# A change to a kernel

A Trainium2 kernel in raw Bass. Each change is traced through the code before it is run; then its result is given, and at the end why.

## The inputs

From the reference program:

~~~python
D_MODEL = 2048
BATCH = 1
SEQ = 256
DEPTH = 1
PLE_DIM = 256
MIX_WIDTH = D_MODEL
HG_KEY = 128
HG_VAL = 128
HG_WIDTH = MIX_WIDTH // 2
HG_HEADS = HG_WIDTH // HG_KEY
ATT_HEAD_DIM = 128
ATT_WIDTH = MIX_WIDTH - HG_WIDTH
ATT_HEADS = ATT_WIDTH // ATT_HEAD_DIM
DILATED_BRANCHES = ((128, 1), (512, 4), (2048, 16))
ATT_BLOCK = 128
CHUNK = 64
D_FF = 5632
CONV_WIDTH = 3
EPS = 1e-6
IN_SIZES = (HG_WIDTH, HG_WIDTH, HG_WIDTH, HG_WIDTH, ATT_WIDTH, ATT_WIDTH, ATT_WIDTH)
IN_COLS = sum(IN_SIZES)
MEM_LEN = 256
HEAD_DIM = 128
N_CONV_GROUPS = 4
CONV_W = N_CONV_GROUPS * HEAD_DIM
CONV_K = 31
N_FOX_HEADS = 8
FOX_W = N_FOX_HEADS * HEAD_DIM
N_MEM_HEADS = 4
MEM_W = N_MEM_HEADS * HEAD_DIM
MIX_W = CONV_W + FOX_W + MEM_W
Q_BLOCK = 128
FORGET_BIAS_INIT = 2.0
D_IN = 3 * CONV_W + 4 * FOX_W + N_FOX_HEADS + 2 * MEM_W
_drawn_inputs = setup_inputs
def setup_inputs(seed=0):
    out = dict(first_inputs(seed))
    for name, value in second_inputs(seed + 1).items():
        if name != "x":
            out[name + "_2"] = value
    return out
def setup_inputs(seed=0):
    import zlib
    import numpy as np
    out = dict(_drawn_inputs(seed))
    spreads = {}
    factors = {'conv_b': 3.489,
     'mem_2': 3.391,
     'norm_g_2': 4.972,
     'mem_norm_g_2': 8.0,
     'b_f_2': 64.0,
     'conv_b_2': 39.043,
     'conv_ln_g_2': 42.152,
     'conv_ln_b_2': 171.871,
     'w_mem_kv_2': 3.228}
    for name, (base, spread) in spreads.items():
        noise = np.random.default_rng([zlib.crc32(name.encode()), seed]).standard_normal(out[name].shape)
        drawn = base * np.exp(spread * noise) if base else spread * noise
        out[name] = __import__('jax').numpy.asarray(drawn.astype(out[name].dtype))
    for name, factor in factors.items():
        out[name] = (out[name] * factor).astype(out[name].dtype)
    return out
~~~

## The kernel

This version passes the check below. Parts that the changes do not touch are left out, as marked.

~~~python
from contextlib import ExitStack
import numpy as np
import concourse.bass as bass
from concourse import mybir
F32 = mybir.dt.float32
F32R = mybir.dt.float32r
BF16 = mybir.dt.bfloat16
U8 = mybir.dt.uint8
ALU = mybir.AluOpType
ACT = mybir.ActivationFunctionType
AX_X = mybir.AxisListType.X
P = 128
T = 256
# ... lines 14 to 24 left out
EPS = 1e-6
SCALE = float(P) ** -0.5
LEVELS = 8
# ... lines 28 to 40 left out
G_FOX, U_FOX = 258, 208
# ... lines 42 to 47 left out
def _vector_columns():
    at = 0
    for name, n in (("lb", HEADS), ("hgrn_norm", HEADS), ("ln_mix_post", KT), ("ln_ffn_pre", KT),
# ... lines 51 to 57 left out
class Chain:
    def __init__(self, eng, sem):
        self.eng, self.sem, self.base, self.j = eng, sem, 0, 0
    def link(self, ins):
        self.j += 1
        ins.then_inc(self.sem, 1)
        self.eng.wait_ge(self.sem, self.base + self.j)
    def enter(self, i, per):
        self.start, self.per = self.base + self.j, per
        self.base, self.j = self.start + i * per, 0
# ... lines 68 to 70 left out
def build(nc, a, out):
    with ExitStack() as ctx:
        def sem(name):
            return ctx.enter_context(nc.semaphore(name))
# ... lines 75 to 93 left out
        ones = sb("ones", [P, P])
# ... lines 95 to 104 left out
        lmask = sb("lmask", [P, LEVELS, 2 * P], U8)
        mult = sb("mult", [P, 3 * P], BF16)
# ... lines 107 to 112 left out
        act_a = sb("act_a", [P, KT, 2 * T], F32R)
# ... lines 114 to 122 left out
        lmask_in = over("lmask_in", big_at, 80 * KB, [P, LEVELS, 2 * P], BF16)
# ... lines 124 to 139 left out
        lev_in = work1("lev_in", [P, LEVELS, T])
# ... lines 141 to 152 left out
        eg = work0("eg", [P, T])
        on1 = work0("on1", [P, T])
        osq = work0("osq", [P, T])
        osb = work0("osb", [P, T])
        var = work0("var", [P, T])
# ... lines 158 to 206 left out
        cpos = work2("cpos", [FOX_ROWS, T // 2])[:, :].bitcast(BF16)
        cneg = work2("cneg", [FOX_ROWS, T // 2])[:, :].bitcast(BF16)
        cpart = [work2(f"cpart{n}", [FOX_ROWS, T // 2])[:, :].bitcast(BF16) for n in range(2)]
        sq4 = work2("sq4", [P, 2, T])
        sq3 = sq4[:, 0, :]
        y_parts = (slice(0, 4), slice(4, 8), slice(8, 10), slice(10, 12), slice(12, 14), slice(14, 16))
        out_parts = (slice(0, 4), slice(4, 8), slice(8, 12), slice(12, 14), slice(14, 16))
        h4 = over("h4", a_at, 0, [P, KT, T])
        o_out = over("o_out", a_at, 16 * KB, [P, KT, T])
        assert at[0] <= nc.sbuf_top, at[0] - nc.sbuf_top
        ps = ctx.enter_context(nc.psum_tensor("ps", [P, 2, 2 * T], F32))
        ps_lev = ctx.enter_context(nc.psum_tensor("ps_lev", [P, 2, 2, T], F32))
        ps_sc = ctx.enter_context(nc.psum_tensor("ps_sc", [P, 2 * T], F32))
        ps_t = ctx.enter_context(nc.psum_tensor("ps_t", [P, 2 * T], F32))
# ... lines 221 to 227 stand in the diff
        whole_outputs = [ps_lev[:, 0, 0, :], ps_lev[:, 1, 0, :], ps_sc[:, 0:T], ps_t[:, 0:T]]
        pair_banks = [*wide_banks, ps_sc[:, :], ps_t[:, :], bank_b[:, :], ps[:, 0, :], ps[:, 1, :]]
        S = {}
        def s(name):
            if name not in S:
                S[name] = sem(name)
            return S[name]
        once = {name: (kind, n + 1) for kind, names in (
            ("summed", ("x_summed", "mixed_summed", "h1_summed", "mem_summed", "y_summed", "h3_summed", "uc_summed",
                        "usq_summed", "h4_summed")),
            ("mean_square", ("uc_ms",)),
            ("normed", ("x_norm", "mixed_norm", "h1_norm", "mem_norm", "y_norm", "h3_norm", "uc_norm", "h4_norm")),
            ("squares_added", ("mem_sum", "uc_sum", "usq_sum")),
            ("vector_made", ("x_halved", "h1_halved", "wfg_ready", "z_abs", "usq_ready", "cs_ready")),
# ... lines 242 to 253 left out
        def step(name, n):
            kind, before = steps[name]
            return s(kind), n + before
# ... lines 257 to 260 left out
        def wait(eng, name, n):
            if not (isinstance(n, int) and n == 0):
                eng.wait_ge(s(name), n)
        def output_made(eng, g, o, last, before):
            eng.wait_ge(*((w_used, g + 1) if o == last else (part_made, before + o + 1)))
# ... lines 266 to 286 left out
        def column(name, i, n=1):
            return vec[:, bass.ds(V[name] + i, n)]
        @block.sync
        def _(sp):
# ... lines 291 to 312 left out
            for dst, name in ((ident, "ident"), (ones, "ones"), (mult, "mult"), (bias_att, "bias_att"),
# ... lines 314 to 347 left out
        def _(act):
            chain = Chain(act, scalar_step)
            link = chain.link
# ... lines 351 to 358 left out
            def inverse_root(t, waits, done):
                act.wait_ge(*waits)
                link(act.activation(t, t, ACT.Ln))
                act.activation(t, t, ACT.Exp, scale=-0.5).then_inc(done, 1)
# ... lines 363 to 385 left out
            norm(rstd[:, :], "x", ps_a)
            def mem_hi(tiles):
                for k in tiles:
                    split_hi(xs_mem[:, k, 0:T], mem_raw[:, k, :], "xs_mem_hi", column("mem_norm_g_2", k))
# ... lines 390 to 392 left out
            def attention_out(n):
                wait(act, "att_out", n + 1)
                act.activation(xs_mix[:, bass.ds(HEADS + n, 1), 0:T], ps_b.unsqueeze(1), ACT.Copy).then_inc(s("att_hi"), 1)
            def recurrence_out(n):
                wait(act, "o_done", n + 1)
                act.activation(xs_mix[:, bass.ds(n, 1), 0:T], osb[:, :].unsqueeze(1), ACT.Copy).then_inc(s("o_hi"), 1)
# ... lines 399 to 411 left out
            def recurrence_squared(i):
                wait(act, "hg_out", i + 1)
                act.activation(osq[:, :], ps_a, ACT.Square).then_inc(s("osq_ready"), 1)
            def first_head():
# ... lines 416 to 428 left out
                tanh(eg, hgx, "hg_lin", "hg_tanh", 0)
                turned(avtok, "av_turned", "avtok_ready", 0)
            def second_head():
# ... lines 432 to 442 left out
                attention_out(0)
# ... lines 444 to 447 left out
                recurrence_squared(0)
                mem_hi(range(12, KT))
                evac(u + 3, 0)
                hi(start, 1, 8, 6)
                evac(u + 4, 1)
                hi(start, 1, 8, 7)
                inverse_root(var[:, :], (s("var_ready"), 1), s("o_norm"))
                turned(vtok, "i_turned", "vtok_ready", 1)
                evac(u + 5, 0)
                hi(start, 1, 8, 8)
                recurrence_out(0)
                attention_exp(1)
                cross(1)
                evac(u + 6, 1)
# ... lines 462 to 490 stand in the diff
                if memory:
                    hi(start, i, 8, 9)
                tanh(eg, hgx, "hg_lin", "hg_tanh", i)
                if memory:
                    cross(i)
                turned(avtok, "av_turned", "avtok_ready", i)
# ... lines 497 to 503 stand in the diff
            second_head()
            with act.Fori(0, HEADS - 4) as n:
                chain.enter(n, 1)
                mixers_head(n + 2, n + 1)
                chain.leave(HEADS - 4)
            mixers_head(HEADS - 2, HEADS - 3, memory=False)
            mixers_head(HEADS - 1, HEADS - 2, memory=False, behind=1)
            attention_turned(HEADS - 1)
            inverse_root(var[:, :], (s("var_ready"), HEADS), s("o_norm"))
            attention_out(HEADS - 1)
            recurrence_out(HEADS - 1)
            ln_ahead()
            for j in range(4):
                act.wait_ge(w_used, U_OUT + j + 1)
# ... lines 518 to 524 left out
            norm(rstd[:, :], "mixed", ps_a)
            def split_h1(c):
                act.wait_ge(*step("h1_made", c + 1))
                for k in range(KT)[quarter(c)]:
                    split_hi(act_a[:, k, 0:T], h[:, k, :], "xs_u_hi", column("ln_ffn_pre", k))
# ... lines 530 to 545 left out
            def mlp_pairs(i, first=False, last=False):
                for q in range(2):
                    u = U_UP + 4 * i + 2 * q
                    pair = 2 * i + q
                    if first and not q:
# ... lines 551 to 557 left out
                        norm(rstd[:, :], "h1", ps_b)
# ... lines 559 to 613 left out
            norm(rstd[:, :], "y", ps_a)
# ... lines 615 to 624 left out
            def split_h3(k):
                act.wait_ge(s("h3_ready"), k + 1)
                act.activation(act_a[:, bass.ds(k, 1), 0:T], h[:, bass.ds(k, 1), :], ACT.Copy,
                               scale=column("norm_g_2", k)).then_inc(s("xs_n_hi"), 1)
# ... lines 629 to 642 left out
            for n in range(GROUPS):
# ... lines 644 to 647 left out
                if n == 0:
                    norm(rstd[:, :], "h3", ps_b)
# ... lines 650 to 664 left out
            def fox_out(n):
                wait(act, "fo_done", n + 1)
                act.activation(xs_y[:, bass.ds(GROUPS + n, 1), 0:T], fo[:, :].unsqueeze(1), ACT.Copy).then_inc(s("fo_hi"), 1)
            def tap_column(tap, k):
                return vec[:, bass.ds(V["taps"] + k * TAPS + tap, 1)]
            def first_taps():
                act.wait_ge(s("u_ready"), GROUPS)
                for k in range(GROUPS):
                    act.activation(uc[:, k, :], upad[:, k, 0:T], ACT.Identity, scale=tap_column(0, k),
                                   bias=column("conv_b_2", k)).then_inc(s("product_made"), 1)
# ... lines 675 to 681 left out
            def fox_head(i, before=None):
                u = U_FOX + 4 * i
                evac(u, 0, G_PG - U_PG)
                hi(G_FOX, i, 4, 3)
                if before is None:
                    first_taps()
                else:
                    tap_products(before, 3)
                evac(u + 1, 1, G_PG - U_PG)
                hi(G_FOX, i, 4, 4)
                if before is None:
                    tap_products(0, 1)
                else:
                    fox_turned(before)
                    tap_products(before, 4)
                evac(u + 2, 0, G_PG - U_PG)
                hi(G_FOX, i, 4, 5)
# ... lines 699 to 708 stand in the diff
                act.activation(fvtok[:, :, :], ps_b.rearrange("p (a b) -> p a b", a=2), ACT.Copy).then_inc(s("fvtok_ready"), 1)
                wait(act, "fox_max", i + 1)
                act.activation(fs[:, 0:P], fs[:, 0:P], ACT.Exp, bias=cols[:, 10:11], accum_out=cols[:, 12:13]).then_inc(s("fox_exp"), 1)
                act.activation(fs[:, P:3 * P], fs[:, P:3 * P], ACT.Exp, bias=cols[:, 11:12], accum_out=cols[:, 13:14]).then_inc(s("fox_exp"), 1)
                if before is not None:
                    tap_products(before, 6)
            fox_head(0)
            with act.Fori(0, HEADS - 1) as n:
                fox_head(n + 1, n)
            def memory_turned(n):
                act.wait_ge(s("mp_turned"), n + 1)
                act.activation(fpT[:, :], ps_t[:, :], ACT.Copy).then_inc(s("mpT_ready"), 1)
            def memory_out(n):
                act.wait_ge(s("mo_done"), n + 1)
                act.activation(xs_y[:, GROUPS + HEADS + n, 0:T], fo[:, :], ACT.Copy).then_inc(s("mo_hi"), 1)
            for n in range(MEM_HEADS):
# ... lines 725 to 728 left out
                if n == 3:
                    inverse_root(mu[:, :], event("uc_ms"), event("uc_norm")[0])
                evac(u + 1, 1, G_PG - U_PG)
                hi(G_MEM, 0, 0, 2 * n + 4)
                memory_out(n - 1) if n else fox_out(HEADS - 1)
# ... lines 734 to 740 left out
                act.activation(fvtok[:, :, :], ps_b.rearrange("p (a b) -> p a b", a=2), ACT.Copy).then_inc(s("mvtok_ready"), 1)
# ... lines 742 to 770 left out
            norm(rstd[:, :], "h4", ps_a)
        @block.vector
        def _(dve):
            chain = Chain(dve, vector_step)
            link = chain.link
# ... lines 776 to 781 left out
            def add(u, b, dst=None):
                dve.wait_ge(small_ready, u + 1)
                dve.tensor_tensor(tmp[:, b, :] if dst is None else dst, ps[:, b, 0:T], small[:, b, :],
                                  ALU.add).then_inc(out_free, 1)
            def scaled(u, b, dst, done, by=None, factor=None):
                dve.wait_ge(out_free, u + 3)
                by = rstd[:, :] if by is None else by
                if factor is None:
# ... lines 790 to 796 left out
            link(dve.memset(eps[:, :], EPS))
# ... lines 798 to 825 left out
            link(dve.tensor_tensor(ex, column("lb", 0, HEADS), column("lb", 0, HEADS), ALU.subtract))
            link(dve.tensor_scalar(ex, ex, 1.0, None, ALU.add))
            link(dve.tensor_tensor(ex, ex, ex, ALU.subtract))
            link(dve.tensor_scalar(half, ex, -0.5, 0.5, ALU.mult, ALU.add))
            link(dve.tensor_tensor(middle, ex, half, ALU.add))
            lo(G_MIX, 0, 8, 4)
            link(dve.tensor_copy(lmask[:, :, :], lmask_in[:, :, :]))
            dve.wait_ge(*event("x_summed"))
            link(dve.memset(sT[:, :], 0.0))
            dve.wait_ge(*event("x_norm"))
            def mem_lo(tiles):
                for k in tiles:
                    dve.wait_ge(*step("xs_mem_hi", k + 1))
                    dve.scalar_tensor_tensor(out=xs_mem[:, k, T:2 * T], in0=mem_raw[:, k, :],
                                             scalar=column("mem_norm_g_2", k), in1=xs_mem[:, k, 0:T].bitcast(F32),
                                             op0=ALU.mult, op1=ALU.subtract).then_inc(s("xs_mem"), 1)
            def recurrence_gain(n):
                wait(dve, "osq_ready", n + 1)
                link(dve.scalar_tensor_tensor(out=on1[:, :], in0=ps_a, scalar=column("hgrn_norm", n), in1=eg[:, :],
# ... lines 845 to 851 stand in the diff
            def attention_split(n):
                wait(dve, "att_hi", n + 1)
                dve.tensor_tensor(xs_mix[:, bass.ds(HEADS + n, 1), T:2 * T], ps_b.unsqueeze(1),
                                  xs_mix[:, bass.ds(HEADS + n, 1), 0:T].bitcast(F32), ALU.subtract).then_inc(s("att_split"), 1)
            def recurrence_normed(n):
                wait(dve, "o_norm", n + 1)
                dve.tensor_tensor(osb[:, :], on1[:, :], var[:, :], ALU.mult).then_inc(s("o_done"), 1)
            def recurrence_split(n):
                wait(dve, "o_hi", n + 1)
                dve.tensor_tensor(xs_mix[:, bass.ds(n, 1), T:2 * T], osb[:, :].unsqueeze(1),
                                  xs_mix[:, bass.ds(n, 1), 0:T].bitcast(F32), ALU.subtract).then_inc(s("mix_done"), 1)
            diag = sT[:, :].rearrange("p (c t) -> p c t", c=3)[:, 0:3:2, :]
            def place_levels(i, levels):
                for n in levels:
                    if n % 2 == 0:
                        wait(dve, "lev_ready", i * 5 + n // 2 + 1)
                    wait(dve, "lev_used", i * LEVELS + n)
                    dve.memset(dummy[:, 0:1], 0.0)
                    mask, made = lmask[:, n, :].rearrange("p (c t) -> p c t", c=2), ps_lev[:, n // 2 % 2, n % 2, :]
                    if n == 0:
                        dst, made = diag, made.rearrange("p (c t) -> p c t", c=2)
                    else:
# ... lines 874 to 876 left out
                    dve.copy_predicated(dst, mask, made).then_inc(s("lev_used"), 1)
            def decay_made(i, levels=5):
                wait(dve, "hf_tanh", i + 1)
                wait(dve, "lev_in_ready", i * LEVELS)
# ... lines 881 to 903 left out
            def gate_made(i):
                wait(dve, "hg_tanh", i + 1)
                link(dve.scalar_tensor_tensor(out=eg[:, :], in0=eg[:, :], scalar=1.0, in1=hgx[:, :],
# ... lines 907 to 935 left out
            def second_head():
# ... lines 937 to 947 left out
                place_levels(0, range(4, LEVELS))
# ... lines 949 to 952 left out
                attention_split(0)
                recurrence_gain(0)
# ... lines 955 to 958 left out
                recurrence_variance(0)
# ... lines 960 to 966 left out
                scaled(u + 5, 0, avT[:, :], "av_ready")
                recurrence_normed(0)
                place_levels(1, range(4))
                attention_max(1)
                recurrence_split(0)
                place_levels(1, range(4, LEVELS))
                add(u + 6, 1)
                scaled(u + 6, 1, hgx[:, :], "hg_lin", factor=0.5)
                lo(start, 1, 8, 9)
                attention_weights(1)
                gate_made(1)
                mem_lo(range(13, KT))
            def mixers_head(i, before, memory=True, behind=0):
                start, u = G_MIX - 2 - behind, U_MIX + i * 8 - 2 - behind
# ... lines 981 to 1015 stand in the diff
                if memory:
                    add(u + 7, 1 - behind, dst=mkv[:, bass.ds(i, 1), :].squeeze(1))
                    lo(start, i, 8, 10)
                gate_made(i)
                if not memory and not behind:
                    lo(start, i, 8, 9)
            first_head()
            second_head()
            with dve.Fori(0, HEADS - 4) as n:
                chain.enter(n, 10)
                mixers_head(n + 2, n + 1)
                chain.leave(HEADS - 4)
            mixers_head(HEADS - 2, HEADS - 3, memory=False)
            mixers_head(HEADS - 1, HEADS - 2, memory=False, behind=1)
            recurrence_gated(HEADS - 1)
            lo(G_MIX - 3, HEADS - 1, 8, 9)
            attention_split(HEADS - 1)
            recurrence_normed(HEADS - 1)
            recurrence_split(HEADS - 1)
            for j in range(4):
                dve.wait_ge(small_ready, U_OUT + j + 1)
                dve.tensor_tensor(mixed[:, j, :], out_banks[j][:, 0:T], small[:, j % 2, :], ALU.add).then_inc(out_free, 1)
                lo(G_OUT, 0, 0, j + 3)
            with dve.Fori(0, 3) as i:
                for j in range(4):
                    add(U_OUT + 4 + 4 * i + j, j % 2, dst=mixed[:, bass.ds(4 + 4 * i + j, 1), :].squeeze(1))
                    lo(G_OUT + 4, i, 4, j + 3)
# ... lines 1043 to 1049 left out
            def split_h1(c):
                for k in range(KT)[quarter(c)]:
                    dve.wait_ge(*step("xs_u_hi", k + 1))
                    dve.scalar_tensor_tensor(out=act_a[:, k, T:2 * T], in0=h[:, k, :], scalar=column("ln_ffn_pre", k),
# ... lines 1054 to 1116 left out
            with dve.Fori(0, FT // 2 - 2) as n:
                chain.enter(n, 4)
                mlp_pairs(n + 1)
                chain.leave(FT // 2 - 2)
# ... lines 1121 to 1168 left out
            def split_h3(k):
                dve.wait_ge(s("xs_n_hi"), k + 1)
                dve.scalar_tensor_tensor(out=act_a[:, bass.ds(k, 1), T:2 * T], in0=h[:, bass.ds(k, 1), :],
                                         scalar=column("norm_g_2", k), in1=act_a[:, bass.ds(k, 1), 0:T].bitcast(F32),
# ... lines 1173 to 1183 left out
            with dve.Fori(0, 3) as n:
                chain.enter(n, 4)
                gate_blocks(n + 1)
                chain.leave(3)
# ... lines 1188 to 1233 left out
            def fox_gated(n):
                wait(dve, "fo_ready", n + 1)
                dve.scalar_tensor_tensor(out=fo[:, :], in0=ps_a, scalar=0.5, in1=fge[:, :],
# ... lines 1237 to 1241 left out
            def fox_head(i, before=None):
                u = U_FOX + 4 * i
                add(u, 0)
                lo(G_FOX, i, 4, 3)
                wait(dve, "fsc_ready", i)
                scaled(u, 0, fqT[:, :], "fq_ready", factor=SCALE)
                if before is None:
                    forget_gate()
                for n, t in enumerate((cpos, cneg)):
                    dve.tensor_scalar(t, cc[:, :], fox_rows[:, bass.ds(i + n * HEADS, 1)],
                                      fox_rows[:, 2 * HEADS + n:2 * HEADS + n + 1], ALU.mult, ALU.add).then_inc(s("c_ready"), 1)
                add(u + 1, 1)
                lo(G_FOX, i, 4, 4)
                scaled(u + 1, 1, fkT[:, :], "fk2_ready")
# ... lines 1256 to 1264 stand in the diff
                link(dve.tensor_tensor(fs[:, 0:3 * P], ps_sc[:, 0:3 * P], bias_fox, ALU.add))
                link(dve.tensor_reduce(cols[:, 8:9], fs[:, 0:P], AX_X, ALU.max))
                link(dve.tensor_reduce(cols[:, 9:10], fs[:, P:3 * P], AX_X, ALU.max))
                dve.tensor_scalar(cols[:, 10:12], cols[:, 8:10], -1.0, None, ALU.mult).then_inc(s("fox_max"), 1)
                lo(G_FOX, i, 4, 6)
                wait(dve, "fox_exp", 2 * i + 2)
                link(dve.reciprocal(cols[:, 14:16], cols[:, 12:14]))
                dve.tensor_scalar(fs[:, 0:P], fs[:, 0:P], cols[:, 14:15], None, ALU.mult).then_inc(s("fp_ready"), 1)
                dve.tensor_scalar(fs[:, P:3 * P], fs[:, P:3 * P], cols[:, 15:16], None, ALU.mult).then_inc(s("fp_ready"), 1)
                if before is not None:
                    fox_split(before)
                twice_gated(fge[:, :], fgx[:, :], "fg_tanh", i + 1)
            fox_head(0)
            with dve.Fori(0, HEADS - 1) as n:
                chain.enter(n, 5)
                fox_head(n + 1, n)
                chain.leave(HEADS - 1)
            uc_mean = ps_lev[:, 0, 0, :]
            uc_square = ps_lev[:, 1, 0, :]
            by_mean = mu[:, :].unsqueeze(1).to_broadcast([P, GROUPS, T])
            def memory_gated(n):
                dve.wait_ge(s("mo_ready"), n + 1)
                dve.scalar_tensor_tensor(out=fo[:, :], in0=ps_a, scalar=0.5, in1=fge[:, :],
# ... lines 1288 to 1292 left out
            for n in range(MEM_HEADS):
                u = U_MEM + 2 * n
                if n == 3:
                    dve.wait_ge(*event("usq_summed"))
                    dve.tensor_scalar(mu[:, :], uc_square, 1.0 / (GROUPS * P), EPS, ALU.mult, ALU.add).then_inc(event("uc_ms")[0], 1)
# ... lines 1298 to 1321 left out
            for k in range(GROUPS):
                dve.tensor_scalar(uc[:, k, :], uc[:, k, :], column("conv_ln_g", k), column("conv_ln_b", k),
# ... lines 1324 to 1372 left out
            dve.scalar_tensor_tensor(out=o_out[:, KT - 1, :], in0=ps[:, 1, 0:T], scalar=column("final_g", KT - 1),
                                     in1=rstd[:, :], op0=ALU.mult, op1=ALU.mult).then_inc(s("o_ready"), 1)
        @block.gpsimd
        def _(pool):
            chain = Chain(pool, pool_step)
            link = chain.link
            def decays(i):
# ... lines 1380 to 1382 left out
                for L in range(LEVELS):
# ... lines 1384 to 1391 left out
                    if L == 0:
                        both = ones[:, :].unsqueeze(1).to_broadcast([P, 2, P])
                        link(pool.tensor_tensor(sfx[:, :].rearrange("p (a b) -> p a b", a=2), both, both, ALU.mult))
                    pool.tensor_tensor(x0, k0, s0, ALU.mult).then_inc(s("lev_in_ready"), 1)
                    if L < LEVELS - 1:
                        pool.wait_ge(s("lev_in_ready"), i * LEVELS + L + 1)
# ... lines 1398 to 1400 left out
            with pool.Fori(0, HEADS - 1) as n:
                chain.enter(n, 23)
                decays(n + 1)
                chain.leave(HEADS - 1)
            def squares_and_gain(count, tile, sq, ready, done, gain):
                link(pool.memset(acc[:, :], 0.0))
                total = acc[:, :].unsqueeze(1)
                with pool.Fori(0, count) as i:
                    chain.enter(i, 1)
# ... lines 1410 to 1412 left out
                    if gain is not None:
                        g = column(gain, i).unsqueeze(2).to_broadcast([P, 1, T])
                        pool.tensor_tensor(tile(i), tile(i), g, ALU.mult).then_inc(step(done + "_gain", 0)[0], 1)
                    pool.wait_ge(*step(done + "_acc", i + 1))
                    chain.leave(count)
# ... lines 1418 to 1434 left out
            with pool.Fori(0, KT // 2) as n:
                chain.enter(n, 4)
# ... lines 1437 to 1439 left out
                chain.leave(KT // 2)
# ... lines 1441 to 1450 left out
            pool.tensor_tensor(y[:, KT - 1, :], y[:, KT - 1, :], column("ln_ffn_post", KT - 1).to_broadcast([P, T]),
# ... lines 1452 to 1478 left out
        def _(pe):
# ... lines 1480 to 1484 left out
            def cells(slot, bank, xs, order, opens=True, closes=True, ready=None):
                for n, c in enumerate(order):
                    if ready is not None:
# ... lines 1488 to 1493 left out
            def whole(start, i, per, j, u, bank, xs, order=tuple(range(KT)), ready=None):
                await_block(start, i, per, j, u)
                cells((start + j) % NS, bank, xs, order, ready=ready).then_inc(w_used, 1)
            def column_sums(dst, srcs, waits, done):
                for n, src in enumerate(srcs):
                    pe.wait_ge(*waits(n))
                    ins = pe.matmul(dst, ones[:, :], src, start=n == 0, stop=n == len(srcs) - 1)
                ins.then_inc(event(done)[0], 1)
            def turn(dst, src, done, inc=1):
                ins = pe.transpose(dst, src, ident[:, :])
                if inc:
                    ins.then_inc(s(done), 1)
            def masked_scores(q, k, terms):
                for t, (c0, c1) in enumerate(((0, P), (P, 3 * P))):
                    rows, n = slice(t * P, t * P + P), c1 - c0
                    for m, (l, r) in enumerate(terms(rows, n)):
                        pe.matmul(ps_sc[:, c0:c1], l, r, start=m == 0, stop=False)
                    ins = pe.matmul(ps_sc[:, c0:c1], q[:, rows], k[:, 0:n], start=not terms(rows, n), stop=True)
                return ins
            def weighted(dst, v, pt):
                pe.matmul(dst, v[:, 0, :], pt[:, 0:T], start=True, stop=False)
# ... lines 1515 to 1522 stand in the diff
                for c in range(3):
                    turn(ps_t[:, c * P:(c + 1) * P], sm[:, c * P:(c + 1) * P], "p_turned", c == 2)
            def attention_out(n):
                wait(pe, "pT_ready", n + 1)
                weighted(ps_b, avtok, pT).then_inc(s("att_out"), 1)
            def levels(i, which):
                for n in which:
                    if 4 <= n < LEVELS and n % 2 == 0:
                        wait(pe, "lev_used", i * LEVELS + n - 2)
                    if n:
                        wait(pe, "lev_in_ready", i * LEVELS + n)
                    keys, queries = (kk, qq) if n == 0 else (lev_in[:, n - 1, :],) * 2
                    if n < LEVELS:
                        width = P if n == 0 else P // 2
                        for c in range(2):
                            tile = slice(c * P, c * P + P)
                            ins = pe.matmul(ps_lev[:, n // 2 % 2, n % 2, c * width:(c + 1) * width], keys[:, tile],
                                            queries[:, tile] if n == 0 else odd(queries[:, tile], 2 ** (n - 1)),
                                            start=True, stop=True)
                    else:
                        ins = pe.matmul(ps_cross, keys[:, 0:P], queries[:, P:T], start=True, stop=True)
                    if n % 2 or n == LEVELS:
                        ins.then_inc(s("lev_ready"), 1)
            def value_turned(i):
                wait(pe, "i_ready", i + 1)
                turn(ps_t[:, 0:P], iT[:, 0:P], None, 0)
                turn(ps_t[:, P:T], iT[:, P:T], "i_turned")
# ... lines 1550 to 1556 stand in the diff
                wait(pe, "ak_ready", i + 1)
                wait(pe, "att_max", i)
                masked_scores(aqT, akT, lambda rows, n: ()).then_inc(s("sc_ready"), 1)
            def attention_value_turned(i):
                wait(pe, "av_ready", i + 1)
                wait(pe, "vtok_ready", i + 1)
                turn(ps_t[:, 0:P], avT[:, 0:P], None, 0)
                turn(ps_t[:, P:T], avT[:, P:T], "av_turned")
            def recurrence_weighted(i):
                wait(pe, "lev_used", (i + 1) * LEVELS)
                wait(pe, "cross_ready", i + 1)
                weighted(ps_a, vtok, sT).then_inc(s("hg_out"), 1)
            def last_block(start, i, u, b):
                await_block(start, i, 8, 6, u + 6)
                cells((start + 6) % NS, b, act_a, range(3 * KT // 4), closes=False)
                levels(i, range(4, LEVELS + 1))
                cells((start + 6) % NS, b, act_a, range(3 * KT // 4, KT), opens=False).then_inc(w_used, 1)
            def first_head():
# ... lines 1575 to 1595 left out
                column_sums(ps_a, [acc[:, :]], lambda n: event("x_halved"), "x_summed")
                cells(3, 1, act_a, range(KT // 4, KT), opens=False).then_inc(w_used, 1)
                whole(G_MIX, 0, 8, 4, u + 4, 0, act_a)
                whole(G_MIX, 0, 8, 5, u + 5, 1, act_a)
                value_turned(0)
                whole(G_MIX, 0, 8, 6, u + 6, 0, act_a)
                attention_scores(0)
                attention_value_turned(0)
            def second_head():
                start, u = G_MIX - 1, U_MIX + 7
                whole(start, 1, 8, 0, u, 1, act_a)
                early_levels(0)
                attention_turned(0)
                whole(start, 1, 8, 1, u + 1, 0, act_a)
                attention_out(0)
                levels(0, range(4, LEVELS + 1))
                whole(start, 1, 8, 2, u + 2, 1, act_a)
                recurrence_weighted(0)
                whole(start, 1, 8, 3, u + 3, 0, act_a)
                recurrence_summed(0)
                whole(start, 1, 8, 4, u + 4, 1, act_a)
                value_turned(1)
                whole(start, 1, 8, 5, u + 5, 0, act_a)
                attention_scores(1)
# ... lines 1620 to 1636 stand in the diff
                attention_scores(i)
                if memory:
                    whole(start, i, 8, 6, u + 6, behind, act_a)
                    levels(i, range(4, LEVELS + 1))
                else:
                    last_block(start, i, u, behind)
                attention_value_turned(i)
# ... lines 1644 to 1650 stand in the diff
                mixers_head(n + 2, n + 1)
            mixers_head(HEADS - 2, HEADS - 3, memory=False)
            mixers_head(HEADS - 1, HEADS - 2, memory=False, behind=1)
            late = (HEADS - 1, 2 * HEADS - 1)
            known = [c for c in range(KT) if c not in late]
            half = len(known) // 2
            pe.wait_ge(s("mix_done"), HEADS - 1)
            await_block(G_OUT, 0, 0, 0, U_OUT)
            cells(G_OUT % NS, 0, xs_mix, known, closes=False)
            recurrence_summed(HEADS - 1)
            attention_turned(HEADS - 1)
            await_block(G_OUT, 0, 0, 1, U_OUT + 1)
            cells((G_OUT + 1) % NS, 1, xs_mix, known[:half], closes=False)
            attention_out(HEADS - 1)
# ... lines 1665 to 1672 left out
            whole(G_OUT, 0, 0, 3, U_OUT + 3, out_banks[3], xs_mix)
            with pe.Fori(0, 3) as i:
                for j in range(4):
                    whole(G_OUT + 4, i, 4, j, U_OUT + 4 + 4 * i + j, j % 2, xs_mix)
            await_block(G_FILL, 0, 0, 0, U_FILL)
            cells(G_FILL % NS, 0, xs_mem, range(KT // 2), closes=False)
            column_sums(ps_a, [acc[:, :]], lambda n: step("mixed_acc", KT), "mixed_summed")
            cells(G_FILL % NS, 0, xs_mem, range(KT // 2, KT), opens=False).then_inc(w_used, 1)
            for j in range(1, 4):
                whole(G_FILL, 0, 0, j, U_FILL + j, j % 2, xs_mem)
# ... lines 1683 to 1696 left out
            column_sums(ps_b, [acc[:, :]], lambda n: event("h1_halved"), "h1_summed")
            cells((G_UP + 3) % NS, 1, act_a, range(KT // 4, KT), opens=False).then_inc(w_used, 1)
            with pe.Fori(0, FT // 2 - 1) as i:
                for j in range(4):
                    whole(G_UP + 4, i, 4, j, U_UP + 4 + 4 * i + j, j % 2, act_a)
# ... lines 1702 to 1717 left out
            def parts(g, outs, last, per, xs, pairs_from=None):
                pe.wait_ge(w_lo, g + 1)
                for o in outs:
                    if pairs_from is None:
# ... lines 1722 to 1738 left out
            column_sums(ps_a, [acc[:, :], y_sq[:, :]], lambda n: step("y_acc", KT - 1 + n), "y_summed")
            parts(G_PE, range(4, 8), 7, 2, xs_p, 0)
            parts(G_PE + 1, range(8), 7, 2, xs_p, 8)
            def keep_clock(n):
                for _ in range(n):
                    pe.matmul(ps_sc[:, 0:P], ones[:, :], ident[:, :], start=True, stop=True)
# ... lines 1745 to 1760 left out
            for j in range(2, 4):
                whole(G_PG, 0, 0, j, U_PG + j, j % 2, xs_h)
            with pe.Fori(0, 3) as i:
                for j in range(4):
                    whole(G_PG + 4, i, 4, j, U_PG + 4 + 4 * i + j, j % 2, xs_h)
# ... lines 1766 to 1773 left out
            column_sums(ps_b, [acc[:, :]], lambda n: step("h3_acc", KT), "h3_summed")
            for j in range(2, 2 * GROUPS):
                whole(G_CONV, 0, 0, j, U_CONV + j, j % 2, act_a)
# ... lines 1777 to 1781 left out
                ins = pe.matmul(logits, wfg_lo[:, k, :], act_a[:, k, 0:T], start=False, stop=k == KT - 1)
            ins.then_inc(s("fl_ready"), 1)
            def fox_turned(n):
                wait(pe, "fp_ready", 2 * n + 2)
                for c in range(3):
                    turn(ps_t[:, c * P:(c + 1) * P], fs[:, c * P:(c + 1) * P], "fp_turned", c == 2)
            def fox_out(n):
                wait(pe, "fvtok_ready", n + 1)
                wait(pe, "fpT_ready", n + 1)
                weighted(ps_a, fvtok, fpT).then_inc(s("fo_ready"), 1)
            def fox_head(i, before=None):
                u = U_FOX + 4 * i
                whole(G_FOX, i, 4, 0, u, 0, act_a)
                whole(G_FOX, i, 4, 1, u + 1, 1, act_a)
# ... lines 1796 to 1804 stand in the diff
                wait(pe, "fox_max", i)
                masked_scores(fqT, fkT, lambda rows, n: ((cpos[:, rows], cneg[:, 0:n]),))\
                    .then_inc(s("fsc_ready"), 1)
                wait(pe, "fv_ready", i + 1)
                turn(ps_b[:, 0:P], fvT[:, 0:P], None, 0)
                turn(ps_b[:, P:T], fvT[:, P:T], "fv_turned")
            fox_head(0)
            with pe.Fori(0, HEADS - 1) as n:
                fox_head(n + 1, n)
            def memory_turned(n):
                pe.wait_ge(s("mp_ready"), 2 * n + 2)
                for t in range(2):
                    for m in range(2):
                        turn(ps_t[:, m * T + t * P:m * T + t * P + P], fs[:, t * T + m * P:t * T + m * P + P],
                             "mp_turned", t and m)
            def memory_out(n):
# ... lines 1821 to 1823 left out
                pe.matmul(ps_a, fvtok[:, 0, :], fpT[:, 0:T], start=True, stop=False)
                pe.matmul(ps_a, fvtok[:, 1, :], fpT[:, T:2 * T], start=False, stop=True).then_inc(s("mo_ready"), 1)
            pe.wait_ge(s("mkv_ready"), HEADS)
            for n in range(MEM_HEADS):
                u = U_MEM + 2 * n
                whole(G_MEM, 0, 0, 2 * n, u, 0, act_a)
                if n:
                    memory_turned(n - 1)
                    whole(G_MEM, 0, 0, 2 * n + 1, u + 1, 1, act_a)
# ... lines 1833 to 1837 left out
                memory_out(n - 1) if n else fox_out(HEADS - 1)
# ... lines 1839 to 1842 left out
                turn(ps_b[:, 0:P], mkv[:, MEM_HEADS + n, 0:P], None, 0)
                turn(ps_b[:, P:T], mkv[:, MEM_HEADS + n, P:T], "mv_turned")
                if n == 0:
                    column_sums(ps_lev[:, 0, 0, :], [sg_c[:, 2, :]], lambda n: event("uc_sum"), "uc_summed")
                if n == 2:
                    column_sums(ps_lev[:, 1, 0, :], [usq[:, 0, :]], lambda n: event("usq_sum"), "usq_summed")
            for k in range(GROUPS):
                whole(G_CG, 0, 0, k, U_CG + k, k % 2, act_a)
# ... lines 1851 to 1859 left out
            with pe.Fori(0, 3) as i:
                for j in range(4):
                    whole(G_OUT2, i, 4, j, U_OUT2 + 4 * i + j, j % 2, xs_y, order,
                          ready=None if j else lambda c: c == 0 and pe.wait_ge(s("xs_yc"), GROUPS))
            for j in range(3):
                whole(G_OUT2, 3, 4, j, U_OUT2 + 12 + j, j % 2, xs_y, order)
# ... lines 1866 to 1875 left out
            column_sums(ps_a, [acc[:, :], sq4[:, 1, :]],
                        lambda n: event("h4_last_sq") if n else step("h4_acc", KT - 1), "h4_summed")
def kernel(**inputs):
# ... lines 1879 to 1919 left out
    vec = np.concatenate([
        vector(get["lb_logits"]), vector(get["hgrn_norm"]), vector(get["ln_mix_post"]),
# ... lines 1922 to 1931 left out
    for level in range(LEVELS - 1):
# ... lines 1933 to 1935 left out
    arrays = {
# ... lines 1937 to 1939 left out
        "ident": np.eye(P, dtype=f32), "ones": np.ones((P, P), f32), "mult": tiles(count).astype(b16),
# ... lines 1941 to 1953 left out
~~~

## The check

Each version is built for the chip and then run in the instruction-level simulator with its race detector on. The run must end, and the outputs must be finite and agree with the reference within bounds. A version can fail by a data race, a semaphore race, a deadlock, NaN or inf, wrong values, a read of memory that it has not written, or a refusal by the build. The simulator fills memory that was never written with NaN and refuses most reads of bytes that still belong to an earlier tile.

## Change 1, to the kernel above

~~~diff
--- before.py
+++ after.py
@@ -221,7 +221,7 @@
         bank_a = ctx.enter_context(nc.psum_tensor("bank_a", [P, 2 * T], F32))
         ps_a, ps_cross = bank_a[:, 0:T], bank_a[:, T:T + P]
         bank_b = ctx.enter_context(nc.psum_tensor("bank_b", [P, 2 * T], F32))
-        ps_b = bank_b[:, 0:T]
+        ps_b, ps_sum = bank_b[:, 0:T], bank_b[:, T:2 * T]
         wide_banks = [ps_lev[:, b, :, :].rearrange("p a b -> p (a b)") for b in range(2)]
         first_outputs = [ps_lev[:, 0, 0, :], ps_lev[:, 1, 0, :], ps_b]
         out_banks = [ps[:, 0, :], ps[:, 1, :], wide_banks[0], ps[:, 1, :]]
@@ -462,29 +462,29 @@
                 hi(start, 1, 8, 9)
                 tanh(eg, hgx, "hg_lin", "hg_tanh", 1)
                 turned(avtok, "av_turned", "avtok_ready", 1)
-                recurrence_squared(1)
             def mixers_head(i, before, memory=True, behind=0):
                 start, u = G_MIX - 2 - behind, U_MIX + i * 8 - 2 - behind
                 evac(u, behind)
                 hi(start, i, 8, 3)
                 tanh(ef, hfx, "hf_lin", "hf_tanh", i, scale=0.5)
+                recurrence_squared(before)
                 attention_turned(before)
                 evac(u + 1, 1 - behind)
                 hi(start, i, 8, 4)
                 tanh(eq, hqx, "hq_lin", "hq_tanh", i)
-                attention_out(before)
                 evac(u + 2, behind)
                 hi(start, i, 8, 5)
-                inverse_root(var[:, :], (s("var_ready"), before + 1), s("o_norm"))
                 evac(u + 3, 1 - behind)
                 hi(start, i, 8, 6)
-                recurrence_out(before)
                 evac(u + 4, behind)
                 hi(start, i, 8, 7)
+                attention_out(before)
                 turned(vtok, "i_turned", "vtok_ready", i)
                 evac(u + 5, 1 - behind)
                 hi(start, i, 8, 8)
+                inverse_root(var[:, :], (s("var_ready"), before + 1), s("o_norm"))
                 attention_exp(i)
+                recurrence_out(before)
                 if not memory:
                     cross(i)
                 evac(u + 6, behind)
@@ -497,7 +497,8 @@
                 if memory:
                     evac(u + 7, 1 - behind)
                     hi(start, i, 8, 10)
-                recurrence_squared(i)
+                if behind:
+                    recurrence_squared(i)
                 if not memory:
                     hi(start, i, 8, 9)
             first_head()
@@ -699,10 +700,11 @@
                 if before is None:
                     tap_products(0, 2)
                 else:
-                    fox_out(before)
                     tap_products(before, 5)
                 evac(u + 3, 1, G_PG - U_PG)
                 hi(G_FOX, i, 4, 6)
+                if before is not None:
+                    fox_out(before)
                 wait(act, "fg_lin", i + 1)
                 act.activation(fge[:, :], fgx[:, :], ACT.Tanh, scale=0.5).then_inc(s("fg_tanh"), 1)
                 wait(act, "fv_turned", i + 1)
@@ -845,7 +847,7 @@
                                               op0=ALU.mult, op1=ALU.mult))
             def recurrence_variance(n):
                 wait(dve, "o_summed", n + 1)
-                dve.tensor_scalar(var[:, :], ps_lev[:, 1, 0, :], 1.0 / P, EPS, ALU.mult, ALU.add).then_inc(s("var_ready"), 1)
+                dve.tensor_scalar(var[:, :], ps_sum, 1.0 / P, EPS, ALU.mult, ALU.add).then_inc(s("var_ready"), 1)
             def recurrence_gated(n):
                 recurrence_gain(n)
                 recurrence_variance(n)
@@ -981,35 +983,36 @@
                 add(u, behind)
                 scaled(u, behind, hfx[:, :], "hf_lin")
                 lo(start, i, 8, 3)
-                recurrence_gated(before)
+                recurrence_gain(before)
                 decay_made(i)
                 add(u + 1, 1 - behind)
                 scaled(u + 1, 1 - behind, hqx[:, :], "hq_lin", factor=0.5)
                 lo(start, i, 8, 4)
                 query_made(i)
-                attention_split(before)
                 add(u + 2, behind)
                 lo(start, i, 8, 5)
                 scaled(u + 2, behind, iT[:, :], "i_ready")
                 add(u + 3, 1 - behind)
                 lo(start, i, 8, 6)
                 scaled(u + 3, 1 - behind, aqT[:, :], "aq_ready", factor=SCALE)
-                recurrence_normed(before)
                 add(u + 4, behind)
                 lo(start, i, 8, 7)
                 scaled(u + 4, behind, akT[:, :], "ak_ready")
-                recurrence_split(before)
+                recurrence_variance(before)
                 place_levels(i, range(4))
+                attention_split(before)
                 add(u + 5, 1 - behind)
                 lo(start, i, 8, 8)
                 scaled(u + 5, 1 - behind, avT[:, :], "av_ready")
                 attention_max(i)
+                recurrence_normed(before)
                 if not memory:
                     place_levels(i, range(4, LEVELS))
                 add(u + 6, behind)
                 if memory:
                     lo(start, i, 8, 9)
                 scaled(u + 6, behind, hgx[:, :], "hg_lin", factor=0.5)
+                recurrence_split(before)
                 if memory:
                     place_levels(i, range(4, LEVELS))
                 attention_weights(i)
@@ -1256,9 +1259,9 @@
                 add(u + 2, 0)
                 lo(G_FOX, i, 4, 5)
                 scaled(u + 2, 0, fvT[:, :], "fv_ready")
+                add(u + 3, 1)
                 if before is not None:
                     fox_gated(before)
-                add(u + 3, 1)
                 scaled(u + 3, 1, fgx[:, :], "fg_lin")
                 wait(dve, "fsc_ready", i + 1)
                 wait(dve, "fp_turned", i)
@@ -1515,8 +1518,7 @@
                 return pe.matmul(dst[:, P:T], v[:, 1, :], pt[:, T:3 * P], start=False, stop=True)
             def recurrence_summed(n):
                 wait(pe, "osq_ready", n + 1)
-                wait(pe, "lev_used", (n + 1) * LEVELS)
-                pe.matmul(ps_lev[:, 1, 0, :], ones[:, :], osq[:, :], start=True, stop=True).then_inc(s("o_summed"), 1)
+                pe.matmul(ps_sum, ones[:, :], osq[:, :], start=True, stop=True).then_inc(s("o_summed"), 1)
             def attention_turned(n):
                 wait(pe, "p_ready", 2 * n + 2)
                 wait(pe, "avtok_ready", n + 1)
@@ -1550,7 +1552,7 @@
             def early_levels(i):
                 wait(pe, "fk_ready", i + 1)
                 wait(pe, "q_ready", i + 1)
-                wait(pe, "var_ready", i)
+                wait(pe, "lev_used", i * LEVELS)
                 levels(i, range(4))
             def attention_scores(i):
                 wait(pe, "aq_ready", i + 1)
@@ -1620,17 +1622,17 @@
                 early_levels(1)
                 last_block(start, 1, u, 1)
                 attention_value_turned(1)
-                recurrence_weighted(1)
             def mixers_head(i, before, memory=True, behind=0):
                 start, u = G_MIX - 2 - behind, U_MIX + i * 8 - 2 - behind
                 whole(start, i, 8, 0, u, behind, act_a)
-                recurrence_summed(before)
+                recurrence_weighted(before)
                 attention_turned(before)
                 whole(start, i, 8, 1, u + 1, 1 - behind, act_a)
-                attention_out(before)
                 whole(start, i, 8, 2, u + 2, behind, act_a)
                 whole(start, i, 8, 3, u + 3, 1 - behind, act_a)
                 whole(start, i, 8, 4, u + 4, behind, act_a)
+                attention_out(before)
+                recurrence_summed(before)
                 value_turned(i)
                 early_levels(i)
                 whole(start, i, 8, 5, u + 5, 1 - behind, act_a)
@@ -1644,7 +1646,8 @@
                 if memory:
                     pe.wait_ge(s("xs_mem"), KT)
                     whole(start, i, 8, 7, u + 7, 1 - behind, xs_mem)
-                recurrence_weighted(i)
+                if behind:
+                    recurrence_weighted(i)
             first_head()
             second_head()
             with pe.Fori(0, HEADS - 4) as n:
@@ -1796,9 +1799,9 @@
                 if before is not None:
                     fox_turned(before)
                 whole(G_FOX, i, 4, 2, u + 2, 0, act_a)
+                whole(G_FOX, i, 4, 3, u + 3, 1, act_a)
                 if before is not None:
                     fox_out(before)
-                whole(G_FOX, i, 4, 3, u + 3, 1, act_a)
                 wait(pe, "c_ready", 2 * i + 2)
                 wait(pe, "fq_ready", i + 1)
                 wait(pe, "fk2_ready", i + 1)
~~~

### Trace

1. The diff, hunk by hunk.
 - PSUM views: `ps_sum = bank_b[:, T:2 * T]` is the upper 1 KiB per partition of the 2 KiB `bank_b`; `ps_b` is the lower half.
 - Scalar mixers: `recurrence_squared(before)` moves to the head's start; `attention_out`, `inverse_root` and `recurrence_out` move later. The squaring at a head's end stays only for `behind`.
 - Scalar fox: `fox_out(before)` moves after `evac(u + 3, ...)`.
 - Vector `recurrence_variance`: reads `ps_sum` instead of `ps_lev[:, 1, 0, :]`.
 - Vector mixers: gain, variance, split, normed and split are spread through the head.
 - Vector fox: `add(u + 3, 1)` moves ahead of `fox_gated`.
 - Tensor `recurrence_summed`: writes `ps_sum` and loses its `lev_used` wait.
 - `early_levels`: waits on `lev_used` at `i * LEVELS` instead of `var_ready`.
 - Tensor mixers: `recurrence_weighted(before)` runs after block 0; `attention_out` and `recurrence_summed` run after block 4.
 - Tensor fox: `fox_out` moves after block 3.

2. Link counts. The scalar loop has `chain.enter(n, 1)`; `inverse_root` holds the one link and is still called once. In the vector loop, `recurrence_gated` was gain plus variance; gain has the link, variance has none. The total of 10 is unchanged.

3. First and last trips of the moved recurrence. `second_head` drops `recurrence_weighted(1)` and `recurrence_squared(1)`; `mixers_head(2, 1)` does both. A middle trip i = 4 does head 3. The call with `HEADS - 2` does head `HEADS - 3`. The last call, `behind=1`, does `HEADS - 2` at its start and `HEADS - 1` at its end. Each head is covered once on both engines, so the `hg_out` and `osq_ready` counts agree.

4. Could `sT` be overwritten before the delayed `recurrence_weighted(before)` reads it? The vector queue runs `recurrence_gain(before)`, which waits `osq_ready`, before `place_levels(i, range(4))`. `osq_ready` follows the scalar wait `wait(act, "hg_out", i + 1)`. `cross(i)` and `turned(vtok, ...)` stand after that squaring on the scalar queue, so `vtok` is safe too. Closed by `hg_out`.

5. Could the cross matmul of `levels(i, ...)` into `bank_a` meet a read of `ps_a`? At n = 6 it waits `lev_used` for 8i + 4, which the vector engine reaches after `recurrence_gain(before)`. That gain followed the scalar squaring. Closed.

6. Does the changed `early_levels` wait protect `ps_lev`? At i = 2 it waits for 16, so all eight levels of head 1 were copied. The sums no longer live there, so `var_ready` is not needed. At i = 0 the helper skips the wait. Closed.

7. Deadlock in the reordered head? The tensor queue's `attention_out(before)` needs `pT_ready`, produced near the head's start. `recurrence_summed(before)` needs `osq_ready`, also early. The vector `recurrence_variance(before)` needs that sum only. `attention_split(before)` needs `att_hi`, which the scalar queue gives before `evac(u + 5, ...)`. Normed waits `o_norm`, given before `attention_exp(i)`; `attention_max(i)` stands before normed on the vector queue, so `attention_exp` can go on to `recurrence_out`. `recurrence_split` waits `o_hi`, given before `evac(u + 6, ...)`. No cycle in the printed lines.

8. Buffer reuse. `on1` and `var` for the next head are written after `recurrence_split` waited `o_hi`, which follows `o_done` of normed. `osq` is rewritten a head later, after `inverse_root` waited `var_ready`. `osb` is rewritten after `recurrence_split` waited `o_hi`, which covers the scalar read, and after the next `o_norm`, which follows `var_ready` from a vector instruction behind that split, which covers the split's own read. `ps_b` is rewritten by the next `attention_out`, whose `attention_turned` waits `p_ready` from `attention_weights(i)`, after `attention_split(before)`. These close.

9. Fox. The scalar tanh into `fge` stays after `fox_out(before)`, which waits `fo_done`; the gated read of the old `fge` is therefore finished. The overwrite of `fvtok` also stands after that wait. The tensor `fox_out` needs `fpT_ready` from the earlier `fox_turned`. `add(u + 3, 1)` needs `evac(u + 3, ...)`, now ahead of the scalar `fox_out`. No cycle; `fox_split` is left out, but it is not moved.

10. Now the new bank. Does anything order accesses to the two halves of `bank_b`? The tensor queue in `mixers_head` has `attention_out(before)`, that is `weighted(ps_b, avtok, pT).then_inc(s("att_out"), 1)`, then directly `pe.matmul(ps_sum, ones[:, :], osq[:, :], start=True, stop=True)`. The only wait between is `wait(pe, "osq_ready", n + 1)`.

11. Can that wait hold the matmul back? Take i = 2, before = 1. The scalar queue runs `recurrence_squared(1)`, then `attention_turned(1)`, which feeds the `pT_ready` that `attention_out(1)` needed. So `osq_ready` has reached 2 already and the sum starts behind the weighted product. Meanwhile the scalar queue passes `evac(u + 4, behind)` and `hi`, then waits `att_out` and reads `ps_b` over 256 columns. No semaphore orders this read and the tensor write to `ps_sum`.

12. Are disjoint columns enough? The PSUM page of the Trainium skill says no: two engines on one bank and quadrant at once collide even at disjoint columns, the hardware does not arbitrate, and semaphores must guard by bank and quadrant. Both accesses cover 128 partitions, so all four quadrants are shared. `has_written` is not the trouble: `weighted` is closed before the sum's `start=True`.

13. Second pair: the vector `recurrence_variance(before)` reads `ps_sum` after `o_summed`, which does not follow the scalar read of `ps_b`. Read against read on one bank is also a collision there. Third pair, in the tail: `recurrence_summed(HEADS - 1)` is followed by `attention_out(HEADS - 1)` writing `ps_b`, with no wait on `var_ready`, while the vector queue may be reading `ps_sum`.

14. The other code keeps banks apart: `recurrence_gain` waits `osq_ready` though it does not read `osq`, which keeps its read of `ps_a` behind the scalar read; levels are released in whole-bank pairs. The old sum lay in `ps_lev`, apart from `ps_b`, fenced by `lev_used` and `var_ready`.

15. Weighing. Buffers, counts and waits otherwise close. The first trip of `mixers_head` puts the `ps_sum` write and the scalar `ps_b` read in one bank with nothing between them, on every schedule unordered. The forecast is a PSUM bank conflict reported as a data race. The remaining doubt is whether the detector compares whole banks or only bytes; by bytes the halves are disjoint and the version would pass.

Verdict before the run: it fails with a data race (chance of passing: 30 in 100).

### Result

The version failed with a data race.

~~~text
PsumBankConflict: PSUM bank conflict (core 0): PE WRITE(bank_b) and the earlier DVE READ(bank_b) both use PSUM bank 7, partitions 0-31, and nothing orders them: the earlier instruction is DVE instruction #103 and engine PE is only synchronized with DVE instructions through #96.
Prior Instruction I-2495 : DVE TensorTensor wait:S[att_hi]>=1 out=[dt.float32r@big_72_set+4352:[[22528, 128], [1, 256]]] in=[dt.float32@bank_b_set:[[512, 128], [1, 256]], dt.float32@big_72_set+4096:[[22528, 128], [1, 256]]] op=AluOpType.subtract  update:S[att_split]++1
Current Instruction I-5409 :  PE Matmult wait:S[osq_ready]>=1 out=[dt.float32@bank_b_set+256:[[512, 128], [1, 256]]] in=[dt.float32@osq_97_set:[[256, 128], [1, 256]], dt.float32@ones_55_set:[[128, 128], [1, 128]]] start_tensor_calc=True stop_tensor_calc=True tile_size=(128, 128) tile_position=(0, 0)  update:S[o_summed]++1
~~~

## Trying a fix

The message sets `attention_split(0)`, the DVE read of `ps_b` after `att_hi` >= 1 (DVE #103), against `recurrence_summed(0)`, the PE write at `bank_b` + 256. PE knows DVE only through #96. Step 12 names the bank rule, but steps 11 and 13 name other pairs. The `ps_sum` line put both in one bank; `osq_ready` comes from ACT and does not cover this DVE read. PE needs `att_split` before each sum. In `mixers_head` the split stands behind `recurrence_variance`, which waits `o_summed`, and behind `place_levels(i, range(4))`, whose levels PE makes after the sum, so the split must move ahead of `recurrence_variance`. In the tail, `mix_done` at `HEADS - 1` covers the earlier split, but `attention_out(HEADS - 1)` needs `var_ready`. Waits at the calls fit, because the tail sums before its attention output.

~~~diff
--- before.py
+++ after.py
@@ -999,7 +999,7 @@
                 lo(start, i, 8, 7)
                 scaled(u + 4, behind, akT[:, :], "ak_ready")
+                attention_split(before)
                 recurrence_variance(before)
                 place_levels(i, range(4))
-                attention_split(before)
                 add(u + 5, 1 - behind)
                 lo(start, i, 8, 8)
@@ -1615,4 +1615,5 @@
                 recurrence_weighted(0)
                 whole(start, 1, 8, 3, u + 3, 0, act_a)
+                wait(pe, "att_split", 1)
                 recurrence_summed(0)
                 whole(start, 1, 8, 4, u + 4, 1, act_a)
@@ -1633,4 +1634,5 @@
                 whole(start, i, 8, 4, u + 4, behind, act_a)
                 attention_out(before)
+                wait(pe, "att_split", before + 1)
                 recurrence_summed(before)
                 value_turned(i)
@@ -1665,4 +1667,5 @@
             await_block(G_OUT, 0, 0, 1, U_OUT + 1)
             cells((G_OUT + 1) % NS, 1, xs_mix, known[:half], closes=False)
+            wait(pe, "var_ready", HEADS)
             attention_out(HEADS - 1)
             cells((G_OUT + 1) % NS, 1, xs_mix, known[half:], opens=False, closes=False)
~~~

Each sum now follows the vector split, which itself waited `att_hi`, so both readers of `ps_b` are done. The next `attention_out` follows the variance through `p_ready`, and in the tail through `var_ready`. The new risk is a deadlock: the moved split needs only `att_hi`, given before `evac(u + 5, ...)`, and the sum's wait needs only that split. Link counts stay. Left-out lines and a hidden second fault are the remaining doubt. Chance of passing: 84 in 100.

The patched version passed the check.

The run confirms that the four edits together pass; no hunk was tested alone, and the patched version was not run on a chip. The added order cures the fault. It gives up part of the change: `attention_split(before)` again stands ahead of `place_levels(i, range(4))`, and the tensor queue now holds the sum, and so `early_levels(i)`, until that split. Moving the sum to a bank apart from `ps_b` is another place to mend; the printed PSUM tensors take all eight banks, so the sum would need its own ordering against that bank's users.

## Why change 1 failed

The PSUM page of the Trainium skill gives the rule: two engines that access one bank and quadrant at once collide, even at disjoint columns, with an error status and wrong data. Before the change the sum lay in `ps_lev`, behind `wait(pe, "lev_used", (n + 1) * LEVELS)`, and `var_ready` kept the next levels behind its read. A chip is exposed to the unpatched fault, most in `mixers_head`, where the sum directly follows `attention_out` (not run).

The trace in hindsight. Steps 10 to 12 decided it: two halves of one bank, with only `osq_ready` between. The pair reported is an earlier one of the same fault: step 11 named the tensor write against the scalar read in the first `mixers_head`, while the checker stopped at the vector split in `second_head`, which the trace did not walk. The result settles step 15's doubt: whole banks are compared. The further pairs of steps 11 and 13 were not reported by a run; the patched version orders them with `att_split` and, in the tail, `var_ready`. Step 2's total of 10 stands in the patched version, which keeps every link and passed. Step 11 leans on the scalar `attention_turned`, and step 8 on `attention_weights`; both bodies are left out.

To carry over. When a matmul output moves into the free half of a PSUM bank, list every other engine's access to that bank in the same quadrants, in each caller of the helper, and find the semaphore, with the queue order on either side of it, that orders each one.
